# A change to a kernel

A Trainium2 kernel in raw Bass. Each change is traced through the code before it is run; then its result is given, and at the end why.

## The inputs

From the reference program:

~~~python
D_MODEL = 1024
BATCH = 1
SEQ = 256
DEPTH = 1
PLE_DIM = 256
EPS = 1e-6
SSD_HEADS = 16
SSD_HEAD_DIM = 64
SSD_INNER = SSD_HEADS * SSD_HEAD_DIM
SSD_GROUPS = 2
SSD_STATE = 64
SSD_CONV = 4
SSD_CHUNK = 128
SSD_CONV_CH = SSD_INNER + 2 * SSD_GROUPS * SSD_STATE
ATT_HEADS = 16
ATT_HEAD_DIM = 64
ATT_INNER = ATT_HEADS * ATT_HEAD_DIM
MOBA_BLOCK = 256
MOBA_TOPK = 3
MOBA_QCHUNK = 16
ROPE_THETA = 10000.0
IN_SPLITS = (SSD_INNER, SSD_CONV_CH, SSD_HEADS, ATT_INNER, ATT_INNER, ATT_INNER, D_MODEL, D_MODEL)
IN_WIDTH = 7440
N_GROUPS = 4
EXPERTS_PER_GROUP = 8
TOPK_IN_GROUP = 2
D_EXPERT = 256
DEPTH_2 = 4
N_MIXERS = 3
N_A_LAYERS = (DEPTH_2 + 2) // 3
N_B_LAYERS = (DEPTH_2 + 1) // 3
N_C_LAYERS = DEPTH_2 // 3
RMS_EPS = 1e-6
CONV_W = 3
NA_HEAD_DIM = 64
NA_HEADS = D_MODEL // NA_HEAD_DIM
GRID_W = 64
NA_MAX_ROWS = 8
NA_COLS = 16
NA_QCOLS = 16
NA_SPAN = NA_QCOLS + NA_COLS
HYENA_ORDER = 2
HYENA_BANDS = 16
HYENA_EMB = 1 + 2 * HYENA_BANDS
HYENA_FILTER_HIDDEN = 64
def setup_inputs(seed=0):
    out = dict(first_inputs(seed))
    for name, value in second_inputs(seed + 1).items():
        if name != "x":
            out[name + "_2"] = value
    return out
def setup_inputs(seed=0):
    import zlib
    import numpy as np
    out = dict(_drawn_inputs(seed))
    spreads = {}
    factors = {'b_router_group': 8.0,
     'ple_norm_w': 3.024,
     'b_q_norm_g_2': 8.0,
     'b_k_norm_g_2': 8.0,
     'b_rpb_2': 34.069,
     'c_short_b_2': 6.837,
     'c_f_b1_2': 8.0,
     'c_f_b2_2': 8.0,
     'c_f_freq_2': 8.0}
    for name, (base, spread) in spreads.items():
        noise = np.random.default_rng([zlib.crc32(name.encode()), seed]).standard_normal(out[name].shape)
        drawn = base * np.exp(spread * noise) if base else spread * noise
        out[name] = __import__('jax').numpy.asarray(drawn.astype(out[name].dtype))
    for name, factor in factors.items():
        out[name] = (out[name] * factor).astype(out[name].dtype)
    return out
~~~

## The kernel

This version passes the check below. Parts that the changes do not touch are left out, as marked.

~~~python
import math
from contextlib import ExitStack
import functools
import numpy as np
import concourse.bass as bass
from concourse import mybir
P = 128
SEQ, D = 256, 1024
TT = SEQ // P
KT = D // P
COLS = 256
RING = 3
# ... lines 13 to 33 left out
MIXER = ("x0 x1 x2 x3 x4 z0 z1 z2 z3 q0 k0 q1 k1 q2 k2 q3 k3 v0 v1 v2 v3 g0 g1 g2 g3 a0 a1 a2 a3 s0 s1 s2 s3").split()
STREAM = [("mixer", len(MIXER)), ("attn_out", 4), ("ple", 1), ("mix_out", 4),
          ("experts", 3 * EXPERTS), ("ple_gate", 4),
          ("a_c0", 4), ("a_u0", 4), ("a_b0", 4), ("a_out0", 4), ("ffn0", MLP_CHUNKS),
          ("b_q0", 1), ("b_k0", 1), ("b_q1", 1), ("b_k1", 1), ("b_q2", 1), ("b_k2", 1), ("b_q3", 1), ("b_k3", 1), ("b_v0", 1), ("b_v1", 1), ("b_v2", 1), ("b_v3", 1),
          ("na_out", 4), ("ffn1", MLP_CHUNKS),
          ("hy_v0", 1), ("hy_a0", 1), ("hy_v1", 1), ("hy_v2", 1), ("hy_a1", 1), ("hy_b0", 1), ("hy_v3", 1), ("hy_a2", 1), ("hy_b1", 1), ("hy_a3", 1), ("hy_b2", 1), ("hy_b3", 1),
          ("hy_out", 4), ("ffn2", MLP_CHUNKS),
          ("a_c1", 4), ("a_u1", 4), ("a_b1", 4), ("a_out1", 4), ("ffn3", MLP_CHUNKS)]
# ... lines 43 to 55 left out
X_STATES = ["input", "mix_out", "experts", "ple", "final", "a_out0", "ffn0", "na_out", "ffn1", "hy_out",
            "ffn2", "a_out1", "ffn3"]
OPERANDS = ["attn", "ssd", "attention", "merged", "moe", "ple", "mix0", "conv0", "ffn0", "mix1", "na",
            "ffn1", "mix2", "hyena", "ffn2", "mix3", "conv1", "ffn3"]
# ... lines 60 to 63 left out
for _i, _a, _b in ((0, "final", "a_out0"), (1, "ffn0", "na_out"), (2, "ffn1", "hy_out"), (3, "ffn2", "a_out1")):
# ... lines 65 to 68 left out
GATED = ["ffn0", "ffn1", "ffn2", "ffn3"]
SPREAD = [_o for _o, *_r in NORMS if _o not in ("moe", "ple")]
QUARTERED = ["experts", "final", "ffn0", "ffn1", "ffn2", "ffn3"]
# ... lines 72 to 74 left out
BEFORE = {"moe": "mix_out", "ple": "experts", "final": "ple_gate", "ffn0": "a_out0", "mix1": "ffn0",
          "ffn1": "na_out", "mix2": "ffn1", "ffn2": "hy_out", "mix3": "ffn2", "ffn3": "a_out1"}
# ... lines 77 to 140 left out
    at = theta * (np.arange(P)[:, None] + 0.5)
# ... lines 142 to 146 left out
class Chunk:
    def __init__(self, number, group=0):
        self.c = group * RING + number
        self.slot = number % RING
        self.turn = group + number // RING
        self.first = number < RING and isinstance(group, int)
        self.more = not (isinstance(group, int) and (number + RING * group + RING >= TOTAL or FIRST_EXPERT - RING <= self.c < FIRST_EXPERT + EXPERT_CHUNKS))
        self.used = self.c + 1 - (EXPERT_CHUNKS if number >= FIRST_EXPERT + EXPERT_CHUNKS else 0)
    def ahead(self):
        new = Chunk.__new__(Chunk)
        new.c, new.slot, new.turn, new.first, new.more = self.c + RING, self.slot, self.turn + 1, False, True
        return new
def expert_chunk(role, e, s):
    after = {"gate": -1, "up": 0, "down": 4}[role]
    if isinstance(e, int):
        step = 4 * e + s
        if step == 0 and role != "down":
            return Chunk(FIRST_EXPERT + (role == "up"))
        if step == STEPS - 1 and role == "down":
            return Chunk(FIRST_EXPERT + EXPERT_CHUNKS - 1)
        return Chunk(FIRST_EXPERT + after + 3 * step)
    return Chunk(FIRST_EXPERT + after + 3 * s, e * 4)
def expert_loop(eng):
    yield 0
    with eng.Fori(1, GROUP_EXPERTS - 1) as e:
        yield e
    yield GROUP_EXPERTS - 1
def last_chunk(name):
    return Chunk(sum(FIRST[name]) - 1)
def in_norm(name, j):
    return name in BEFORE.values() and isinstance(j, int) and j == FIRST[name][1] - 1
def chunks(eng, name):
    c0, n = FIRST[name]
    j = 0
    if c0 == 0:
        for j in range(RING):
            yield j, Chunk(j)
        j = RING
    groups = min(n - j, TOTAL - RING - c0 - j) // RING
    if groups > 1:
        with eng.Fori(0, groups) as g:
            for r in range(RING):
                yield g * RING + (j + r), Chunk(c0 + j + r, g)
        j += groups * RING
    for r in range(j, n):
        yield r, Chunk(c0 + r)
def mlp_peel(name):
    return {"ffn0": 1, "ffn1": 2, "ffn3": 1}.get(name, 0)
def mlp_rounds(eng, name):
    c0, n = FIRST[name]
    rounds = n // 3 - 1
    peel = mlp_peel(name)
    yield 0, c0 + 2, 0
    with eng.Fori(1, rounds - peel) as g:
        yield g, c0 + 2, g
    for i in range(rounds - peel, rounds):
        yield i, c0 + 2 + 3 * i, 0
class Chain:
    def __init__(self, eng, sem):
        self.eng, self.sem, self.count, self.extra = eng, sem, 0, 0
    def link(self, ins):
        self.count += 1
        ins.then_inc(self.sem, 1)
        self.eng.wait_ge(self.sem, self.extra + self.count)
    def begin(self, i, per_round):
        self.start, self.per_round = self.count, per_round
        self.extra = i * per_round
    def end(self, rounds):
        assert self.count - self.start == self.per_round, (self.count - self.start, self.per_round)
        self.count = self.start + rounds * self.per_round
        self.extra = 0
def flat(ap, n):
    dims = " ".join(f"d{i}" for i in range(len(ap.shape)))
    return ap.rearrange(f"{dims} -> ({dims})").rearrange("(r n) -> r n", n=n)
def build(nc, A, out):
    f32, f32r, i32, u32 = mybir.dt.float32, mybir.dt.float32r, mybir.dt.int32, mybir.dt.uint32
    ALU, ACT, AX = mybir.AluOpType, mybir.ActivationFunctionType, mybir.AxisListType
    SUB, ADD, MUL, POW = ALU.subtract, ALU.add, ALU.mult, ALU.pow
    ds = bass.ds
    ctx = ExitStack()
    with ctx:
        def sb(name, shape, dt=f32):
            return ctx.enter_context(nc.sbuf_tensor(name, shape, dt))
        def sem(name):
            return ctx.enter_context(nc.semaphore(name))
        raw = [sb(f"raw{i}", [P, CHUNK]) for i in range(RING)]
        ring_hi = sb("ring_hi", [P, RING, CHUNK], f32r)
# ... lines 234 to 250 left out
        def at(name, shape, offset, dt=f32):
            size = int(np.prod(shape[1:])) * 4
            assert offset + size <= limit, (name, offset + size, limit)
            return nc.alloc_sbuf_tensor_at(name, shape, dt, offset=work0 + offset)
        KB = 1024
# ... lines 256 to 305 left out
        rstd = at("rstd", [P, SEQ], 17 * KB)
        probs = [at(f"probs{u}", [P, 2, TRI], (87 + 3 * u) * KB) for u in range(2)]
        probs_t = [at(f"probs_t{u}", [P, 2, TRI], 100 * KB + 512 + 3 * u * KB) for u in range(2)]
        at_max = [at(f"at_max{u}", [P, 2, TT], 107 * KB + 512 + 96 * u) for u in range(2)]
        at_sum = [at(f"at_sum{u}", [P, 2, TT], 107 * KB + 512 + 96 * u + 32) for u in range(2)]
        at_inv = [at(f"at_inv{u}", [P, 2, TT], 107 * KB + 512 + 96 * u + 64) for u in range(2)]
        merge_t = at("merge_t", [P, 2, SEQ], 74 * KB)
        NA_SPANS = SEQ // GRID_W + 2
        NA_RUN = (NA_SPANS - 1) * (2 * NA_COLS - 1) + GRID_W
        na_bias = at("na_bias", [P, HEADS, NA_SPANS * GRID_W], 16 * KB)
        na_runs = at("na_runs", [P, HEADS, NA_RUN], 64 * KB)
        na_probs = [at(f"na_probs{b}", [P, 2, TT * SEQ], (40 + 4 * b) * KB) for b in range(2)]
        na_turned = [at(f"na_turned{b}", [P, 2, TT * SEQ], o * KB) for b, o in enumerate((58, 62, 66, 70, 74, 86))]
        q_square = at("q_square", [P, 2, SEQ], 102 * KB)
        k_square = at("k_square", [P, 2, SEQ], 104 * KB)
        headones = at("headones_sb", [P, P], 90 * KB)
        flip = at("flip_sb", [P, P], 91 * KB + 512)
        na_mask = at("na_mask_sb", [P, GRID_W], 90 * KB + 512)
        qk_gain = at("qk_gain", [P, 2], 90 * KB + 768)
        rate = at("rate", [P, KT // 2, 2, TT, 4], 106 * KB)
        rate_in = at("rate_in", [P, KT // 2, 2, TT, 4], 106 * KB + 256)
        na_max = [at(f"na_max{b}", [P, 2, TT], 91 * KB + 96 * b) for b in range(2)]
        na_sum = [at(f"na_sum{b}", [P, 2, TT], 91 * KB + 96 * b + 32) for b in range(2)]
        na_inv = [at(f"na_inv{b}", [P, 2, TT], 91 * KB + 96 * b + 64) for b in range(2)]
        own_hi = [at(f"own_hi{q}", [P, KT, P], (8 + 4 * q) * KB, f32r) for q in range(N_GROUPS - 1)]
        own_lo = [at(f"own_lo{q}", [P, KT, P], (20 + 4 * q) * KB, f32r) for q in range(N_GROUPS - 1)]
        y_hi = at("y_hi", [P, TT, D], 8 * KB, f32r)
        y_lo = at("y_lo", [P, TT, D], 16 * KB, f32r)
        ple_y = at("ple_y", [P, TT * D], 32 * KB)
        sets_hi = [ring_hi, at("second_hi", [P, RING, CHUNK], 60 * KB, f32r)]
        sets_lo = [ring_lo, at("second_lo", [P, RING, CHUNK], 84 * KB, f32r)]
        silu_g = at("silu_g", [P, 2 * SEQ], 40 * KB)
        silu_e = at("silu_e", [P, COLS], 40 * KB)
        hid_t = at("hid_t", [P, COLS], 42 * KB)
        hid = at("hid", [P, 2, SEQ], 42 * KB)
# ... lines 341 to 346 stand in the diff
        w_route = at("w_route", [P, KT, NL], T0)
        b_route = at("b_route", [P, NL], T0 + 1152)
        moe_gain = at("moe_gain", [P, KT], T0 + 1312)
        iota_slots = at("iota_slots_sb", [P, SEQ], T0 + 1376)
        before = at("before_sb", [P, P], T0 + 2400)
        ones_r = at("ones_r", [P, P], T0 + 2912, f32r)
        logits_f = at("logits_f", [NL, SEQ], 58 * KB + 512)
        before_r = at("before_r", [P, P], T0 + 3424, f32r)
        r_hi = at("r_hi", [P, KT, NL], T0 + 3936, f32r)
        r_lo = at("r_lo", [P, KT, NL], T0 + 5088, f32r)
        pick = at("pick", [P, TT, SEQ], 56 * KB + 512)
        pick_t = at("pick_t", [P, TT, SEQ], T0 + 2400, f32r)
        logits = at("logits", [P, TT, NL], R0 + 1344)
        assert T0 + 6240 <= 59 * KB + 256
        g_pad = at("g_pad", [P, TT, 8], R0 + 1664)
        g_top = at("g_top", [P, TT, 8], R0 + 1728)
        g_idx = at("g_idx", [P, TT, 8], R0 + 1792, u32)
        g_idxf = at("g_idxf", [P, TT], R0 + 1856)
        g_cols = at("g_cols", [P, TT, 3, N_GROUPS], 59 * KB + 512, f32r)
        g_hot = g_cols[:, :, 0, :].bitcast(f32)
        small_at = R0 + 3008
        def tiny(name, shape, dt=f32):
            nonlocal small_at
            here, small_at = small_at, small_at + -(-int(np.prod(shape[1:])) * 4 // 32) * 32
            assert small_at <= T0
            return at(name, shape, here, dt)
        g_pos, pos = tiny("g_pos", [P, TT, N_GROUPS]), tiny("pos", [P, TT])
        g_fit, g_split = tiny("g_fit", [P, N_GROUPS]), tiny("g_split", [P, 1])
        g_next, g_wrap = tiny("g_next", [P, N_GROUPS]), tiny("g_wrap", [P, N_GROUPS])
        g_order, g_side = tiny("g_order", [P, N_GROUPS]), tiny("g_side", [P, N_GROUPS])
        order_i = tiny("order_i", [P, 2 * N_GROUPS], i32)
        tok_w, slot_w = tiny("tok_w", [P, TT, 10]), tiny("slot_w", [P, TT, 10])
        slot_in, part_w = tiny("slot_in", [P, TT, N_GROUPS]), tiny("part_w", [P, TT, N_GROUPS - 1, 9])
        visit_w = tiny("visit_w", [P, VISITS, 9])
        g_neg = at("g_neg", [P, TT], R0 + 1952)
# ... lines 382 to 441 left out
        chunk_used = sem("chunk_used")
# ... lines 443 to 453 left out
        silu_ready, banks_read, hid_ready = sem("silu_ready"), sem("banks_read"), sem("hid_ready")
# ... lines 455 to 501 left out
        def parts_of(operand):
            if operand in ("ssd", "attention"):
                return (ssd_hi, ssd_lo) if operand == "ssd" else (attn_hi, attn_lo)
            return (g_hi, g_lo) if operand in ("merged", "mix0", "ffn0", "na", "hyena", "mix3", "ffn3") else (h_hi, h_lo)
# ... lines 506 to 550 left out
        def _(sp):
# ... lines 552 to 556 left out
            def load_cols(name, w, first_col, after=()):
                view = w.rearrange("(k p) n -> p k n", p=P)
                for j, s in chunks(sp, name):
                    load(s, view[:, :, ds(j * COLS + first_col, COLS)], KT)
                    if isinstance(j, int) and j in after:
# ... lines 562 to 576 left out
            def load_mlp(name, gate, up, down, after_first=None):
# ... lines 578 to 580 left out
                for i, c, g in mlp_rounds(sp, name):
# ... lines 582 to 584 left out
                    if isinstance(i, int) and i == 0 and after_first:
# ... lines 586 to 713 left out
            for q, (t, m) in enumerate(QUARTERS):
                sp.wait_ge(x_quarter, 4 * QUARTERED.index("ffn3") + q + 1)
# ... lines 716 to 720 left out
        def _(pe):
            def wait_parts(s):
                pe.wait_ge(lo_ready, s.c + 1)
            def product_f(s, operand, first, between={}, bank=None):
                bank = pair(s.slot) if bank is None else bank
                hi = w_hi[s.slot][:, :].rearrange("p (k n) -> p k n", k=KT)
                lo = w_lo[s.slot][:, :].rearrange("p (k n) -> p k n", k=KT)
# ... lines 728 to 732 left out
                for n, (a, k) in enumerate(order):
# ... lines 734 to 737 left out
                    for w, h in ((hi, h_h), (hi, h_l), (lo, h_h)):
                        last = pe.matmul(bank[:, a, :], w[:, k, a * P:(a + 1) * P], h[:, k, :],
                                         start=(k == 0 and w is hi and h is h_h and (a == 0 or not first)),
                                         stop=(k == KT - 1 and w is lo), skip_group_check=first)
                last.then_inc(chunk_used, 1)
            def product_t(s, operand, first, between={}, bank=None):
                bank = pair(s.slot) if bank is None else bank
                hi = w_hi[s.slot][:, :].rearrange("p (k n) -> p k n", k=KT)
                lo = w_lo[s.slot][:, :].rearrange("p (k n) -> p k n", k=KT)
                h_h, h_l = parts_of(operand)
                for t in range(TT):
                    for k in range(KT):
# ... lines 750 to 753 left out
                        for h, w in ((h_h, hi), (h_h, lo), (h_l, hi)):
                            last = pe.matmul(bank[:, t, :], h[:, k, t * P:(t + 1) * P], w[:, k, :],
                                             start=(k == 0 and w is hi and h is h_h),
                                             stop=(k == KT - 1 and h is h_l))
                last.then_inc(chunk_used, 1)
            def project(name, product, operand, after=()):
                slot = None
                for j, s in chunks(pe, name):
                    slot = s.slot if slot is None else slot
                    wait_parts(s)
                    if isinstance(j, int) and DRAINED[name] + j < RING:
# ... lines 765 to 768 left out
                    if isinstance(j, int) and j in after:
# ... lines 770 to 816 left out
            def steps_product():
                pe.wait_ge(dt_step, 1)
                for k in range(KT):
                    for w, h in ((w_dt_hi, h_hi), (w_dt_hi, h_lo), (w_dt_lo, h_hi)):
                        last = pe.matmul(misc[0:HEADS, 0:SEQ], w[:, k, :], h[:, k, :], start=(k == 0 and w is w_dt_hi and h is h_hi),
                                         stop=(k == KT - 1 and w is w_dt_lo))
# ... lines 823 to 929 left out
            def attn_out_terms(j, q):
                s = Chunk(FIRST["attn_out"][0] + j)
                hi = w_hi[s.slot][:, :].rearrange("p (k n) -> p k n", k=KT)
                lo = w_lo[s.slot][:, :].rearrange("p (k n) -> p k n", k=KT)
# ... lines 934 to 936 left out
                for k in (2 * q, 2 * q + 1):
                    wait_operand("attention", k)
                    for a in range(2):
                        for w, h in ((hi, attn_hi), (hi, attn_lo), (lo, attn_hi)):
                            last = pe.matmul(out_bank(j)[:, a, :], w[:, k, a * P:(a + 1) * P], h[:, k, :],
                                             start=(k == 0 and a == 0 and w is hi and h is attn_hi),
                                             stop=(k == KT - 1 and w is lo), skip_group_check=True)
                if q == 3:
                    last.then_inc(chunk_used, 1)
# ... lines 946 to 994 left out
                rotate_chunk(6)
                project_mx(27, {1: lambda: score_pair(1)})
                score_pair(2)
                turn_pair(0)
                project_mx(28, {2: lambda: (score_pair(3), sum_squares(1), turn_pair(1)), 3: lambda: score_pair(4)})
                project_mx(29,
                           {1: lambda: (values_of_pair(0), turn_pair(2), values_of_pair(1)),
                            2: lambda: (rotate_chunk(7), values_of_pair(2), score_pair(5))})
                turn_pair(3)
                project_mx(30)
                project_mx(31, {2: lambda: (turn_pair(4), score_pair(6), turn_pair(5), values_of_pair(3), score_pair(7))})
                project_mx(32, {1: lambda: values_of_pair(4), 2: lambda: (values_of_pair(5), turn_pair(6))})
                attn_out_terms(1, 0)
                attn_out_terms(0, 0)
                attn_out_terms(0, 1)
                turn_pair(7)
                values_of_pair(6)
                attn_out_terms(1, 1)
                attn_out_terms(0, 2)
                values_of_pair(7)
                attn_out_terms(1, 2)
                attn_out_terms(0, 3)
                attn_out_terms(1, 3)
            def down(s, start, stop):
                hi = w_hi[s.slot][:, :].rearrange("p (k n) -> p k n", k=2)
                lo = w_lo[s.slot][:, :].rearrange("p (k n) -> p k n", k=2)
                for k, t in [(k, t) for k in range(2) for t in range(TT)]:
                    for h, w in ((hid_hi, hi), (hid_hi, lo), (hid_lo, hi)):
                        for m in range(2):
                            last = pe.matmul(acc[:, 2 * t + m, :], h[:, k, t * P:(t + 1) * P],
                                             w[:, k, m * HALF:(m + 1) * HALF],
                                             start=(start and k == 0 and h is hid_hi and w is hi),
                                             stop=(stop and k == 1 and h is hid_lo), skip_group_check=True)
                last.then_inc(chunk_used, 1)
            def down_last(s, after):
                hi = w_hi[s.slot][:, :].rearrange("p (k n) -> p k n", k=2)
# ... lines 1031 to 1040 stand in the diff
                if after:
                    turn(after, 1)
                    turn(after, 2, (0,))
                    turn(after, 2, (1,))
                    turn(after, 3)
            def mlp(name, operand, after, beside=()):
                c0, n = FIRST[name]
                base = ROUNDS[name]
                for r in range(2):
                    wait_parts(Chunk(c0 + r))
                    product_f(Chunk(c0 + r), operand, r == 0)
                    if r == 0:
                        spread_inv(operand)
                for i, c, g in mlp_rounds(pe, name):
                    wait_parts(Chunk(c, g))
                    pe.wait_ge(gate_scaled, i + (base + 1))
                    product_f(Chunk(c, g), operand, False)
                    wait_parts(Chunk(c + 1, g))
                    pe.wait_ge(banks_read, i + (base + 1))
                    product_f(Chunk(c + 1, g), operand, False)
                    wait_parts(Chunk(c + 2, g))
                    pe.wait_ge(hid_ready, i + (base + 1))
                    down(Chunk(c + 2, g), isinstance(i, int) and i == 0, False)
                    if isinstance(i, int) and i in beside:
                        beside[i]()
                wait_parts(Chunk(c0 + n - 1))
                pe.wait_ge(hid_ready, base + n // 3)
                down_last(Chunk(c0 + n - 1), after)
            def turn_p():
                pe.wait_ge(p_loaded, 16)
                for a in range(2):
                    for t in range(TT):
                        last = pe.transpose(misc[:, a * SEQ + t * P:a * SEQ + (t + 1) * P],
                                            p_t[:, t, a * P:(a + 1) * P], ident[:, :])
                last.then_inc(p_turned_ple, 1)
            def ple():
# ... lines 1077 to 1079 left out
                hi = w_hi[s.slot][:, :].rearrange("p (k n) -> p k n", k=2)
                lo = w_lo[s.slot][:, :].rearrange("p (k n) -> p k n", k=2)
                for t in range(TT):
                    for m in range(2):
                        for k in range(2):
                            for h, w in ((p_hi, hi), (p_hi, lo), (p_lo, hi)):
                                last = pe.matmul(acc[:, 2 * t + m, :], h[:, k, t * P:(t + 1) * P],
                                                 w[:, k, m * HALF:(m + 1) * HALF],
                                                 start=(k == 0 and h is p_hi and w is hi), stop=(k == 1 and h is p_lo))
                last.then_inc(chunk_used, 1)
            def route():
                for k in range(KT):
                    wait_operand("moe", k)
                    for w, h in ((r_hi, h_hi), (r_hi, h_lo), (r_lo, h_hi)):
                        last = pe.matmul(misc[0:NL, 0:SEQ], w[:, k, :], h[:, k, :],
                                         start=(k == 0 and w is r_hi and h is h_hi), stop=(k == KT - 1 and w is r_lo))
# ... lines 1096 to 1131 left out
            def experts():
# ... lines 1133 to 1143 left out
                def down_visit(e, v, i):
# ... lines 1145 to 1148 left out
                    hi = sets_hi[s % 2][:, 2, :].rearrange("p (k n) -> p k n", k=2)
                    lo = sets_lo[s % 2][:, 2, :].rearrange("p (k n) -> p k n", k=2)
                    first = isinstance(e, int) and e == 0 and v < 2
                    final = isinstance(e, int) and e == GROUP_EXPERTS - 1 and v == VISITS - 1
                    for m in range(2):
# ... lines 1154 to 1157 left out
                        for k in range(2):
                            for h, w in ((hid_hi, hi), (hid_hi, lo), (hid_lo, hi)):
                                last = pe.matmul(bank, h[:, k, 0:P], w[:, k, m * HALF:(m + 1) * HALF],
                                                 start=(first and k == 0 and h is hid_hi and w is hi),
                                                 stop=(k == 1 and h is hid_lo), skip_group_check=True)
# ... lines 1163 to 1167 left out
                for e in expert_loop(pe):
                    for v in range(VISITS):
                        s, i = max(v - 1, 0), e * VISITS + v
                        if v == 0 and not isinstance(e, int):
# ... lines 1172 to 1175 left out
                        if v >= 2 and isinstance(e, int) and e == 0:
                            pe.wait_ge(o_hi_ready, v - 1)
                            pe.wait_ge(o_lo_ready, v - 1)
                        for k in range(KT):
# ... lines 1180 to 1182 left out
                            hi, lo = sets_hi[s % 2][:, 0:2, cols], sets_lo[s % 2][:, 0:2, cols]
# ... lines 1184 to 1187 left out
                            for h, w in ((h_h, hi), (h_h, lo), (h_l, hi)):
                                last = pe.matmul(pair(v % RING), h, w, start=(k == 0 and h is h_h and w is hi),
                                                 stop=(k == KT - 1 and h is h_l))
# ... lines 1191 to 1196 left out
            def unsort(after):
                for q, (t, m) in enumerate(QUARTERS):
                    pe.wait_ge(y_low, 2 * m + 2)
                    for s in range(TT):
                        for y in (y_hi, y_lo):
                            last = pe.matmul(unsorted_bank(q), pick_t[:, s, t * P:(t + 1) * P],
                                             y[:, s, m * HALF:(m + 1) * HALF], start=(s == 0 and y is y_hi),
                                             stop=(s == 1 and y is y_lo))
# ... lines 1205 to 1269 left out
            def na_out():
                c0 = FIRST["na_out"][0]
                def terms(s, ks):
                    hi = w_hi[s.slot][:, :].rearrange("p (k n) -> p k n", k=KT)
                    lo = w_lo[s.slot][:, :].rearrange("p (k n) -> p k n", k=KT)
                    for k in ks:
                        wait_operand("na", k)
                        for t in range(TT):
                            for h, w in ((g_hi, hi), (g_hi, lo), (g_lo, hi)):
                                last = pe.matmul(pair(s.slot)[:, t, :], h[:, k, t * P:(t + 1) * P], w[:, k, :],
                                                 start=(k == 0 and t == 0 and w is hi and h is g_hi),
                                                 stop=(k == KT - 1 and h is g_lo), skip_group_check=True)
# ... lines 1282 to 1290 left out
                for j in range(2):
                    terms(Chunk(c0 + j), (KT - 2, KT - 1)).then_inc(chunk_used, 1)
                for j in (2, 3):
                    turn("ffn1", j - 2)
                    begin(j)
                    product_t(Chunk(c0 + j), "na", False)
                turn("ffn1", 2)
                turn("ffn1", 3)
# ... lines 1299 to 1402 left out
            def out_terms(j, q):
                s = Chunk(FIRST["hy_out"][0] + j)
                hi = w_hi[s.slot][:, :].rearrange("p (k n) -> p k n", k=KT)
                lo = w_lo[s.slot][:, :].rearrange("p (k n) -> p k n", k=KT)
# ... lines 1407 to 1412 left out
                for k in (2 * q, 2 * q + 1):
                    wait_operand("hyena", k)
                    for t in range(TT):
                        for h, w in ((g_hi, hi), (g_hi, lo), (g_lo, hi)):
                            last = pe.matmul(pair(s.slot)[:, t, :], h[:, k, t * P:(t + 1) * P], w[:, k, :],
                                             start=(k == 0 and t == 0 and w is hi and h is g_hi),
                                             stop=(k == KT - 1 and h is g_lo), skip_group_check=True)
                if q == 3:
                    last.then_inc(chunk_used, 1)
            def hy_out():
                turn("ffn2", 0)
                out_terms(2, 3)
                turn("ffn2", 1)
# ... lines 1426 to 1429 left out
                turn("ffn2", 2)
                turn("ffn2", 3)
# ... lines 1432 to 1492 left out
            project("a_out0", product_t, "conv0", turns("ffn0"))
            mlp("ffn0", "ffn0", "mix1")
            neighborhood()
            na_out()
            mlp("ffn1", "ffn1", "mix2", {8: lambda: filter_layer(0), 9: lambda: filter_layer(1)})
            hyena()
            hy_out()
            mlp("ffn2", "ffn2", "mix3")
# ... lines 1501 to 1503 left out
            project("a_out1", product_t, "conv1", turns("ffn3"))
            mlp("ffn3", "ffn3", None)
        @block.gpsimd
        def _(pool):
# ... lines 1508 to 1525 left out
            for operand in SQUARED[1:]:
# ... lines 1527 to 1533 left out
                if operand == "ffn0":
                    pool.wait_ge(late_tables, 16 * LATE_DMAS)
                    pool.wait_ge(bias_loaded, 16 * 4)
                    for h in range(0, HEADS, 2):
# ... lines 1538 to 1540 left out
                        pool.wait_ge(hid_ready, ROUNDS["ffn0"] + h // 2 + 2)
# ... lines 1542 to 1544 left out
        def _(act):
            def part(s):
                if s.more:
                    act.wait_ge(chunk_used, s.used)
                    high(s.ahead())
# ... lines 1550 to 1552 left out
            def parts(name, after=(), urgent=False):
                for j, s in chunks(act, name):
                    if urgent and isinstance(j, int) and j in after:
# ... lines 1556 to 1558 left out
                    if not urgent and isinstance(j, int) and j in after:
# ... lines 1560 to 1589 left out
            def silu_gate(base, i):
                act.wait_ge(gate_scaled, i + (base + 1))
                if not (isinstance(i, int) and base + i == 0):
                    act.wait_ge(banks_read, i + base)
                act.activation(silu_g[:, :], gate_in[:, :, :].rearrange("p a n -> p (a n)"), ACT.Silu).then_inc(silu_ready, 1)
            def parts_mlp(name, beside=()):
# ... lines 1596 to 1600 left out
                for i, c, g in mlp_rounds(act, name):
# ... lines 1602 to 1604 left out
                    if isinstance(i, int) and i in beside:
# ... lines 1606 to 1812 left out
            act.wait_ge(chunk_used, FIRST_EXPERT)
# ... lines 1814 to 1829 left out
            def high_hid(i):
                act.wait_ge(hid_turned, i + 1)
                act.activation(hid_hi[:, :, 0:P], misc[:, 0:SEQ].rearrange("p (a n) -> p a n", a=2), ACT.Copy).then_inc(hid_high, 1)
            act.wait_ge(visit_ready, 1)
            for e in expert_loop(act):
                for v in range(VISITS):
                    s, i = max(v - 1, 0), e * VISITS + v
                    early = isinstance(e, int) and e == 0
# ... lines 1838 to 1845 left out
                    if v and not (isinstance(e, int) and e * N_GROUPS + s + 2 >= STEPS):
# ... lines 1847 to 1858 left out
            for j, s in chunks(act, "ple_gate"):
                act.wait_ge(chunk_used, s.used)
# ... lines 1861 to 1875 left out
            parts("a_out0", norm_columns("ffn0"))
            parts_mlp("ffn0")
# ... lines 1878 to 1944 left out
            parts("na_out", norm_columns("ffn1"))
            parts_mlp("ffn1", {8: lambda: filter_sine(0), 9: lambda: filter_sine(1)})
# ... lines 1947 to 2037 left out
            parts("hy_out", norm_columns("ffn2"))
            parts_mlp("ffn2")
# ... lines 2040 to 2043 left out
            parts("a_out1", norm_columns("ffn3"))
            parts_mlp("ffn3")
        @block.vector
        def _(dve):
            chain = Chain(dve, dve_chain)
            link = chain.link
            def part(s):
                if s.more:
                    low(s.ahead())
            def low(n):
                dve.wait_ge(hi_ready, n.c + 1)
                dve.tensor_tensor(w_lo[n.slot][:, :], raw[n.slot][:, :], w_hi[n.slot][:, :].bitcast(f32), SUB)\
                    .then_inc(lo_ready, 1)
            def drain(name, read, after=(), urgent=False):
                for j, s in chunks(dve, name):
                    dve.wait_ge(chunk_used, s.used)
                    read(j, pair(s.slot), s).then_inc(drained, 1)
                    if urgent and isinstance(j, int) and j in after:
# ... lines 2062 to 2064 left out
                    if not urgent and isinstance(j, int) and j in after:
# ... lines 2066 to 2081 left out
            def low_turned(operand, kk):
                n = NORM_OF[operand]
                for a in range(2):
                    k = 2 * kk + a
                    dve.wait_ge(fhi_ready, n * KT + 2 * kk + 2)
                    last = dve.scalar_tensor_tensor(out=parts_of(operand)[1][:, k, :], in0=turn_bank(operand, kk)[:, a, :],
                                                    scalar=gain_of(operand, k),
                                                    in1=parts_of(operand)[0][:, k, :].bitcast(f32),
                                                    op0=MUL, op1=SUB)
# ... lines 2091 to 2110 left out
            def finish_quarter(name, q):
# ... lines 2112 to 2115 left out
                else:
                    dve.wait_ge(chunk_used, last_chunk(name).used)
                dve.tensor_tensor(xs, xs, acc[:, 2 * t + m, :], ADD).then_inc(x_quarter, 1)
            def split_h(src, tiles=KT):
                link(dve.tensor_copy(h_hi[:, 0:tiles, :], src))
                link(dve.tensor_tensor(h_lo[:, 0:tiles, :], src, h_hi[:, 0:tiles, :].bitcast(f32), SUB))
# ... lines 2122 to 2131 left out
            def drain_mx(c):
                kind, j, bank = MIXER[c][0], int(MIXER[c][1]), mx_bank(c)
                dve.wait_ge(chunk_used, c + 1)
# ... lines 2135 to 2149 left out
            def split_w_dt():
                dve.wait_ge(mixer_tables, MIXER_DMAS * 16)
                link(dve.tensor_copy(w_dt_hi[:, :, :], w_dt[:, :, :]))
                dve.tensor_tensor(w_dt_lo[:, :, :], w_dt[:, :, :], w_dt_hi[:, :, :].bitcast(f32), SUB).then_inc(dt_step, 1)
# ... lines 2154 to 2220 left out
            def gaps(i):
# ... lines 2222 to 2227 left out
                for h in range(2):
                    for t, (a, b, q0) in enumerate(((0, SEQ, 0), (SEQ, TRI, P))):
                        last = dve.tensor_scalar(decay[u][:, h, a:b], acc[:, u, h * SEQ + q0:(h + 1) * SEQ],
                                                 cum_t[:, t, 2 * i + h:2 * i + h + 1], 0.0, SUB, ALU.min)
# ... lines 2232 to 2256 left out
            def low_group(g):
                dve.wait_ge(y_squared, 3 * g + 3)
                tiles = slice(4 * g, 4 * g + 4)
                dve.tensor_tensor(ssd_lo[:, tiles, :], pj[:, tiles, :], ssd_hi[:, tiles, :].bitcast(f32), SUB).then_inc(y_normed, 1)
# ... lines 2261 to 2296 left out
            def low_of_pair(i):
                dve.wait_ge(o_hi, i + 1)
                dve.tensor_tensor(attn_lo[:, i, :], misc[:, 0:SEQ], attn_hi[:, i, :].bitcast(f32), SUB).then_inc(o_read, 1)
# ... lines 2300 to 2474 left out
                return dve.tensor_tensor(pj[:, ds(j * 2, 2), :], pj[:, ds(j * 2, 2), :], merge_t[:, :, :], ADD)
            def split_merged(j):
                tiles = slice(2 * j, 2 * j + 2)
                dve.wait_ge(drained, DRAINED["attn_out"] + j + 1)
                link(dve.tensor_copy(g_hi[:, tiles, :], pj[:, tiles, :]))
                dve.tensor_tensor(g_lo[:, tiles, :], pj[:, tiles, :], g_hi[:, tiles, :].bitcast(f32), SUB).then_inc(m_split, 1)
            def split_p():
                dve.wait_ge(p_split, 1)
                dve.tensor_tensor(p_lo[:, :, :], misc[:, :].rearrange("p (a n) -> p a n", a=2), p_hi[:, :, :].bitcast(f32), SUB)\
                    .then_inc(p_low, 1)
            drain("attn_out", lambda j, bank, s: merge(j, out_bank(j), s), {0: lambda: split_merged(0), 1: lambda: split_merged(1),
                                      2: lambda: (split_merged(2), split_p()), 3: lambda: split_merged(3)}, urgent=True)
            signal(h_ready)
            part(Chunk(FIRST["ple"][0]))
            dve.wait_ge(router_tables, 16 * ROUTER_DMAS)
            link(dve.tensor_copy(r_hi[:, :, :], w_route[:, :, :]))
            link(dve.tensor_tensor(r_lo[:, :, :], w_route[:, :, :], r_hi[:, :, :].bitcast(f32), SUB))
            link(dve.tensor_copy(ones_r[:, :], ones[:, :]))
            link(dve.tensor_copy(before_r[:, :], before[:, :]))
            drain_x("mix_out", "moe")
            def gated(name, beside=(), weighted=False):
                c0, n = FIRST[name]
                base = ROUNDS[name]
                def scale_gate(i, c):
                    dve.wait_ge(chunk_used, c.used)
                    dve.wait_ge(silu_ready, i + base)
                    dve.tensor_tensor(gate_in[:, :, :], pair(c.slot), over_tokens(inv_b), MUL).then_inc(gate_scaled, 1)
                def product(i, c):
                    dve.wait_ge(silu_ready, i + (base + 1))
                    if not weighted:
                        g = silu_g[:, :].rearrange("p (a n) -> p a n", a=2)
                        link(dve.tensor_tensor(g, g, over_tokens(inv_b), MUL))
                    dve.wait_ge(hid_ready, i + base)
                    dve.wait_ge(chunk_used, c.used)
                    dve.tensor_tensor(hid[:, :, :], silu_g[:, :].rearrange("p (a n) -> p a n", a=2), pair(c.slot), MUL)\
                        .then_inc(banks_read, 1)
# ... lines 2511 to 2519 stand in the diff
                part(Chunk(c0 + 1))
                split(0)
                rounds = n // 3 - 1
                looped = rounds - 1 - mlp_peel(name)
                for i, c, g in mlp_rounds(dve, name):
                    if g is i and not isinstance(i, int):
                        chain.begin(i - 1, 2)
# ... lines 2527 to 2535 stand in the diff
                    if isinstance(i, int) and i in beside:
                        beside[i]()
            def short_conv(layer):
                cols = ROW["a_conv_w_2"] + layer * 3 * KT
                def rest(j):
                    tiles = slice(2 * j, 2 * j + 2)
                    for m in (2 * j, 2 * j + 1):
                        dve.wait_ge(a_first, layer * KT + m + 1)
                        dve.scalar_tensor_tensor(out=acv[:, m, 1:], in0=cu[:, m, 0:SEQ - 1], scalar=params[:, cols + m:cols + m + 1],
                                                 in1=acv[:, m, 1:], op0=MUL, op1=ADD).then_inc(a_taps, 1)
                    for k, m in enumerate((2 * j, 2 * j + 1)):
                        dve.wait_ge(a_taps, 2 * KT * layer + 4 * j + k + 1)
                        w = cols + 2 * KT + m
                        dve.scalar_tensor_tensor(out=acv[:, m, 0:SEQ - 1], in0=cu[:, m, 1:], scalar=params[:, w:w + 1],
                                                 in1=acv[:, m, 0:SEQ - 1], op0=MUL, op1=ADD).then_inc(a_taps, 1)
                    dve.wait_ge(a_taps, 2 * KT * layer + 4 * j + 4)
                    link(dve.tensor_tensor(acv[:, tiles, :], acv[:, tiles, :], over_tokens(inv_b), MUL))
                def split(j):
                    tiles = slice(2 * j, 2 * j + 2)
                    dve.wait_ge(drained, DRAINED[f"a_b{layer}"] + j + 1)
                    link(dve.tensor_copy(h_hi[:, tiles, :], acv[:, tiles, :]))
                    dve.tensor_tensor(h_lo[:, tiles, :], acv[:, tiles, :], h_hi[:, tiles, :].bitcast(f32), SUB).then_inc(a_split, 1)
                    if j == KT // 2 - 1:
                        signal(h_ready)
                drain(f"a_u{layer}", lambda j, bank, s: dve.tensor_tensor(
                    cu[:, 2 * j:2 * j + 2, :], bank, pj[:, KT + 2 * j:KT + 2 * j + 2, :], MUL),
                      {j: lambda j=j: rest(j) for j in range(KT // 2)}, urgent=True)
                drain(f"a_b{layer}", lambda j, bank, s: dve.tensor_tensor(
                    acv[:, 2 * j:2 * j + 2, :], bank, acv[:, 2 * j:2 * j + 2, :], MUL),
                      {j: lambda j=j: split(j) for j in range(KT // 2)}, urgent=True)
            def filter_angle(layer):
                dve.wait_ge(hyena_tables, 16 * HYENA_DMAS)
                dve.wait_ge(f_summed, layer + 1)
                link(dve.tensor_scalar(f_hid[:, :], misc[:, layer * SEQ:(layer + 1) * SEQ], (f_b1, f_b2)[layer][:, 0:1],
                                       f_freq[:, 0:1], ADD, MUL))
# ... lines 2571 to 2601 left out
            link(dve.tensor_tensor(g_order[:, :], g_next[:, :], g_wrap[:, :], SUB))
# ... lines 2603 to 2619 left out
            dve.tensor_tensor(e_gap[:, :], e_top[:, :, 1], e_top[:, :, 0], SUB).then_inc(gaps_e, 1)
# ... lines 2621 to 2640 left out
            def low_to(c, dst, hi):
                dve.wait_ge(hi_ready, c.c + 1)
                dve.tensor_tensor(dst, raw[c.slot][:, :], hi.bitcast(f32), SUB).then_inc(lo_ready, 1)
# ... lines 2644 to 2647 left out
            def low_sorted(kk):
                dve.wait_ge(sorted_hi, 2 * kk + 2)
                for k in (2 * kk, 2 * kk + 1):
                    last = dve.scalar_tensor_tensor(out=h_lo[:, k, :], in0=pair_of(acc[:, kk, :])[:, k % 2, :],
                                                    scalar=moe_gain[:, k:k + 1], in1=h_hi[:, k, :].bitcast(f32), op0=MUL, op1=SUB)
# ... lines 2653 to 2675 left out
            def low_hid(i):
                dve.wait_ge(hid_high, i + 1)
                dve.tensor_tensor(hid_lo[:, :, 0:P], misc[:, 0:SEQ].rearrange("p (a n) -> p a n", a=2),
                                  hid_hi[:, :, 0:P].bitcast(f32), SUB).then_inc(hid_low, 1)
            dve.wait_ge(visit_ready, 1)
            for e in expert_loop(dve):
                for v in range(VISITS):
                    s, i = max(v - 1, 0), e * VISITS + v
                    if not (isinstance(e, int) and e == 0 and v == 0):
# ... lines 2685 to 2688 left out
                    weight = visit_w[:, v, e:e + 1] if isinstance(e, int) else \
# ... lines 2690 to 2692 left out
                    if v and not (isinstance(e, int) and e * N_GROUPS + s + 2 >= STEPS):
# ... lines 2694 to 2696 left out
            for m in range(2):
                for t in range(TT):
                    dve.wait_ge(y_high, 2 * m + t + 1)
                    cols = slice(m * HALF, (m + 1) * HALF)
                    dve.tensor_tensor(y_lo[:, t, cols], acc[:, 2 * t + m, :], y_hi[:, t, cols].bitcast(f32), SUB).then_inc(y_low, 1)
# ... lines 2702 to 2734 left out
            drain_x("a_out0", "ffn0")
            spread("ffn0")
            gated("ffn0")
# ... lines 2738 to 2742 left out
            def drain_na(name, read):
                s = Chunk(FIRST[name][0])
                dve.wait_ge(chunk_used, s.used)
# ... lines 2746 to 2794 left out
            def out_low(j):
                dve.wait_ge(mixed_high, j + 1)
                tiles = slice(2 * j, 2 * j + 2)
                dve.tensor_tensor(g_lo[:, tiles, :], pair_of(misc[:, :]), g_hi[:, tiles, :].bitcast(f32), SUB).then_inc(mixed_low, 1)
# ... lines 2799 to 2850 left out
            drain_x("na_out", "ffn1")
            spread("ffn1")
            gated("ffn1", {8: lambda: (join_ways(), filter_angle(0)), 9: lambda: filter_angle(1)})
            norm_quarters("mix2")
            spread("mix2")
            def drain_hy(name):
                c = FIRST[name][0] - HY_FIRST
                dve.wait_ge(chunk_used, last_chunk(name).used)
# ... lines 2859 to 2882 left out
            def keep_h(j, part):
# ... lines 2884 to 2888 left out
                dve.tensor_tensor(hs[j][:, 2 * part + 1, :], first, second, SUB).then_inc(h_kept, 1)
# ... lines 2890 to 2900 left out
            def fold(i):
# ... lines 2902 to 2910 left out
                dve.tensor_tensor(u_f[:, 1, :, :], low, high, SUB).then_inc(u_folded, 1)
            def product(i):
# ... lines 2913 to 2923 left out
                link(dve.tensor_tensor(ys[:, 0, :, :], ys[:, 0, :, :], z_t[:, :, :], SUB))
                link(dve.tensor_tensor(z_t[:, :, :], u_q, re, MUL))
                dve.tensor_tensor(ys[:, 1, :, :], ys[:, 1, :, :], z_t[:, :, :], ADD).then_inc(ys_ready, 1)
            def gated_z(i):
# ... lines 2928 to 2934 left out
                link(dve.tensor_tensor(z_t[:, :, P:SEQ][:, :, ::-1], z_t[:, :, 0:P], halves[:, :, 1, :], SUB))
# ... lines 2936 to 2945 left out
            def out_lows(j):
                dve.wait_ge(mixed_high, KT // 2 + j + 1)
                tiles = slice(2 * j, 2 * j + 2)
                dve.tensor_tensor(g_lo[:, tiles, :], hv[:, tiles, :], g_hi[:, tiles, :].bitcast(f32), SUB).then_inc(mixed_low, 1)
# ... lines 2950 to 3037 left out
            drain_x("hy_out", "ffn2")
            spread("ffn2")
            gated("ffn2")
# ... lines 3041 to 3045 left out
            drain_x("a_out1", "ffn3")
            spread("ffn3")
            gated("ffn3")
            for q in range(len(QUARTERS)):
                finish_quarter("ffn3", q)
# ... lines 3051 to 3055 left out
    for part in (TWO_PI_1, TWO_PI_2, TWO_PI_3):
        link(dve.scalar_tensor_tensor(out=angle, in0=k, scalar=-part, in1=angle, op0=ALU.mult, op1=ALU.add))
# ... lines 3058 to 3079 left out
~~~

## The check

Each version is built for the chip and then run in the instruction-level simulator with its race detector on. The run must end, and the outputs must be finite and agree with the reference within bounds. A version can fail by a data race, a semaphore race, a deadlock, NaN or inf, wrong values, a read of memory that it has not written, or a refusal by the build. The simulator fills memory that was never written with NaN and refuses most reads of bytes that still belong to an earlier tile.

## Change 1, to the kernel above

~~~diff
--- before.py
+++ after.py
@@ -341,6 +341,8 @@
         gate_in = at("gate_in", [P, 2, SEQ], 102 * KB)
         hid_hi = at("hid_hi", [P, 2, SEQ], 44 * KB, f32r)
         hid_lo = at("hid_lo", [P, 2, SEQ], 46 * KB, f32r)
+        end_hi = at("end_hi", [P, 2, SEQ], 8 * KB, f32r)
+        end_lo = at("end_lo", [P, 2, SEQ], 10 * KB, f32r)
         R0 = 48 * KB
         NL = N_GROUPS + EXPERTS
         T0 = 52 * KB
@@ -1031,10 +1033,10 @@
                 lo = w_lo[s.slot][:, :].rearrange("p (k n) -> p k n", k=2)
                 for q, (t, m) in enumerate(QUARTERS):
                     for k in range(2):
-                        for h, w in ((hid_hi, hi), (hid_hi, lo), (hid_lo, hi)):
+                        for h, w in ((end_hi, hi), (end_hi, lo), (end_lo, hi)):
                             last = pe.matmul(acc[:, 2 * t + m, :], h[:, k, t * P:(t + 1) * P],
                                              w[:, k, m * HALF:(m + 1) * HALF], start=False,
-                                             stop=(k == 1 and h is hid_lo), skip_group_check=True)
+                                             stop=(k == 1 and h is end_lo), skip_group_check=True)
                     last.then_inc(chunk_used if q == 3 else acc_done, 1)
                     if q == 2 and after:
                         turn(after, 0)
@@ -2511,9 +2513,9 @@
                     dve.wait_ge(banks_read, i + (base + 1))
                     if weighted:
                         link(dve.tensor_tensor(hid[:, :, :], hid[:, :, :], comb[:, ds(i, 1), :].to_broadcast([P, 2, SEQ]), MUL))
-                def split(i):
-                    link(dve.tensor_copy(hid_hi[:, :, :], hid[:, :, :]))
-                    dve.tensor_tensor(hid_lo[:, :, :], hid[:, :, :], hid_hi[:, :, :].bitcast(f32), SUB).then_inc(hid_ready, 1)
+                def split(i, hi=hid_hi, lo=hid_lo):
+                    link(dve.tensor_copy(hi[:, :, :], hid[:, :, :]))
+                    dve.tensor_tensor(lo[:, :, :], hid[:, :, :], hi[:, :, :].bitcast(f32), SUB).then_inc(hid_ready, 1)
                 scale_gate(0, Chunk(c0))
                 part(Chunk(c0))
                 product(0, Chunk(c0 + 1))
@@ -2527,9 +2529,13 @@
                     scale_gate(i + 1, Chunk(c, g))
                     part(Chunk(c, g))
                     product(i + 1, Chunk(c + 1, g))
-                    part(Chunk(c + 1, g))
-                    dve.wait_ge(chunk_used, Chunk(c + 2, g).used)
-                    split(i + 1)
+                    if isinstance(i, int) and i == rounds - 1:
+                        split(i + 1, end_hi, end_lo)
+                        part(Chunk(c + 1, g))
+                    else:
+                        part(Chunk(c + 1, g))
+                        dve.wait_ge(chunk_used, Chunk(c + 2, g).used)
+                        split(i + 1)
                     part(Chunk(c + 2, g))
                     if g is i and not isinstance(i, int):
                         chain.end(looped)
~~~

### Trace

1. The diff, hunk by hunk.
 - Allocation: adds `end_hi` at work offset 8 KB and `end_lo` at 10 KB, each `[P, 2, SEQ]` f32r. Each takes 2·256·4 = 2048 bytes per partition, so together they span 8 to 12 KB.
 - `down_last` (PE): the stationary operands change from `hid_hi`/`hid_lo` to `end_hi`/`end_lo`, and `stop` is keyed on `end_lo`. PSUM `acc`, `chunk_used` and `acc_done` are unchanged.
 - `split` (DVE): gains `hi` and `lo` parameters that default to the old buffers. `hid_ready` is still incremented once.
 - `gated` round body: when `isinstance(i, int) and i == rounds - 1`, it splits into the end buffers before `part(Chunk(c + 1, g))` and drops the `chunk_used` wait for chunk c+2. Otherwise the old body runs.

2. Space and operand legality. 12 KB lies far below offsets already in use, such as `gate_in` at 102 KB, so `at` does not assert. Both tensors are f32r, like `hid_hi`. The copy and the subtract run on VectorE between SBUF operands, and TensorE reads SBUF f32r as before. The views `h[:, k, t * P:(t + 1) * P]` have the same shape, with partitions on dim 0. No refusal appears here.

3. Who else uses bytes 8 to 12 KB? Among the printed allocations, `own_hi0` covers 8 to 12 KB and `y_hi` covers 8 to 16 KB. Both belong to the experts phase, which precedes ffn0. `na_bias` starts at 16 KB, above the new pair. Lines 256 to 305 and 382 to 441 are left out, so any further tenant, such as a hyena buffer, is not known.

4. Is the removed wait needed in the last round? It kept `hid_hi` and `hid_lo` from being overwritten while `down(Chunk(c + 2, g), ...)` still read them. With the end buffers as the destination, that hazard is gone for this split. `hid` itself is touched only by DVE: `product` waits `hid_ready, i + base`, which is the completion of the previous split, before rewriting it. The copy into the end buffer is followed by `link`, so the subtract sees it.

5. Does any later DVE write rely on the dropped wait? `part(Chunk(c + 2, g))` calls `low(s.ahead())`, which writes `w_lo` in chunk c+2's slot. `low` waits `hi_ready, n.c + 1`. ACT's `part` runs `act.wait_ge(chunk_used, s.used)` before `high(s.ahead())`, so `hi_ready` at that value already carries the completion of `down`. The slot is protected through ACT.

6. Could the swapped order deadlock? In a static last round, `split` waits on nothing but its own link. The following `part(Chunk(c + 1, g))` waits for ACT's high part, which depends on `chunk_used` for c+1 and a load. PE's `down` for c+2 waits `hid_ready, i + (base + 1)`, already given by the previous split. No cycle forms.

7. Do the chain counts hold? The loop body is marked with `chain.begin(i - 1, 2)`: one link in `product` and one in `split`. In the dynamic body `isinstance(i, int)` is false, so only the else branch is emitted, giving two links. In a static last round the end split also has one link. `chain.end(looped)` stays consistent.

8. Which names reach the new branch? `mlp_rounds` yields a static 0, then `Fori(1, rounds - peel)` with a register index, then `range(rounds - peel, rounds)` as ints. `mlp_peel` returns `{"ffn0": 1, "ffn1": 2, "ffn3": 1}.get(name, 0)`.
 - ffn0 and ffn3, peel 1: the loop covers 1 to rounds − 2, and the static tail is rounds − 1. The branch is taken and the end buffers are written.
 - ffn1, peel 2: the static tail is rounds − 2 and rounds − 1, and the branch is taken at the last. `beside` keys 8 and 9 fit a two-round static tail with rounds = 10.
 - ffn2: the name is absent from the dictionary, so peel is 0. The loop is `Fori(1, rounds)`, and `range(rounds, rounds)` is empty.

9. Running ffn2 with rounds = 10 for concreteness:
 - The first trip has i = 0, static. 0 == 9 is false, so `split(1)` goes to `hid_hi`/`hid_lo`.
 - A middle trip such as 5 is emitted from the loop body with a register i, so it goes to `hid_hi`/`hid_lo`.
 - The last trip, 9, is the same emitted body. `isinstance(i, int)` is false, so `split(i + 1)` again writes `hid_hi`/`hid_lo`.
 
 No ffn2 instruction writes `end_hi` or `end_lo`. The guard assumes a peeled last round that this MLP does not have.

10. What does ffn2's `down_last` read? `mlp("ffn2", "ffn2", "mix3")` ends with `pe.wait_ge(hid_ready, base + n // 3)` and then `down_last(Chunk(c0 + n - 1), after)`. The wait is met by the looped split: 1 from `split(0)` plus 10 from the rounds gives 11 = n // 3. The matmuls then use `(end_hi, hi), (end_hi, lo), (end_lo, hi)` unconditionally. Those bytes hold ffn1's last hidden block, or whatever hyena data was later placed there. The true last block sits unread in `hid_hi`/`hid_lo`.

11. How does that show? The bytes were written by ffn1's static last round, so they are not unwritten memory and need not be NaN. That write precedes the read by a whole mixer with waits between DVE and PE: ffn1's `down_last` waited on it through `hid_ready`. The stale read is therefore ordered. No wait is missing on this path, and nothing hangs. `acc` accumulates a product of a foreign activation block with ffn2's last down weights. That replaces a full 256-wide hidden slice for all 256 tokens, and the sum enters x, then mix3 and ffn3.

12. Remaining place: `turn(after, 0)` at q == 2 comes before the q == 3 matmuls that read the end pair. If the `after` operand shared bytes 8 to 12 KB, a race could arise. The placement of `g_hi` and `h_hi` is not printed, so this stays open and carries little weight.

13. Weighing. The static-tail MLPs ffn0, ffn1 and ffn3 hold together on the printed lines. ffn2 is wrong on every schedule, since its last hidden block goes to one buffer pair while its last down product reads another. The forecast is a run that ends with finite but wrong outputs. A race from an unprinted alias is the lesser possibility.

Verdict before the run: it gives wrong values (chance of passing: 4 in 100).

### Result

The version read memory that it had not written, or went out of bounds.

~~~text
RuntimeError: Attempt to read data for sbuf tensor end_hi_154 (id: 128) accessed memory that's potentially conflicting with
  - hx_212 (line 254, 
~~~

## Trying a fix

Steps 9 and 10 found this fault. The message, cut after `line 254`, names the buffer `down_last` reads, `end_hi_154`, and `hx_212`, likely the later hyena tenant of those bytes. A repair must give `ffn2` a static last round that writes the end pair.

~~~diff
--- before.py
+++ after.py
@@ -192,5 +192,5 @@
         yield r, Chunk(c0 + r)
 def mlp_peel(name):
-    return {"ffn0": 1, "ffn1": 2, "ffn3": 1}.get(name, 0)
+    return {"ffn0": 1, "ffn1": 2, "ffn2": 1, "ffn3": 1}.get(name, 0)
 def mlp_rounds(eng, name):
     c0, n = FIRST[name]
~~~

All printed users take their rounds from `mlp_rounds`, so the last round of `ffn2` becomes static on each engine and its split fills the end pair before `down_last`. The `looped` count drops by one with the loop, and the peeled round adds its own two links. Left-out uses of the peel and a left-out tenant of 8 to 12 KB, such as the `mix3` operand, remain risks, but smaller ones. Chance of passing: 83 in 100.

The patched version passed the check.

The run confirms that peeling `ffn2` lets the check pass; the patched version was not run on a chip. The patch cures the fault and keeps the whole change, giving up only the looped form of `ffn2`'s last round. "A repair must give `ffn2` a static last round" is too strong: `down_last` could read `hid_hi` and `hid_lo` for `ffn2`. The message names `hx_212` as conflicting with the end pair; that it is a hyena buffer was a guess at left-out lines.

## Why change 1 failed

The deciding rule is the stated check's: most reads of bytes that still belong to another tile are refused, as this one was, before any output is compared. Before the change, `split` and `down_last` named the same pair, `hid_hi` and `hid_lo`, in every MLP, so for the pair that `down_last` reads it made no difference whether a last round was static or looped. By the code, a chip would be harmed as well: it would multiply foreign bytes by ffn2's last down weights.

The trace in hindsight. Steps 8 to 10 found the cause. Step 11 went wrong in classifying it: "The bytes were written by ffn1's static last round, so they are not unwritten memory and need not be NaN." It tested only NaN and ordering, and skipped the other half of the stated check, which "refuses most reads of bytes that still belong to an earlier tile". Step 10 had itself allowed "whatever hyena data was later placed there", and step 3 had left later tenants of 8 to 12 KB open.

The printed code calls `hyena()` between `mlp("ffn1", ...)` and `mlp("ffn2", ...)`, and `at` gives hand-chosen, overlapping offsets. A reuse there was thus a live possibility, to be ranked as a refused read ahead of wrong values, though the placement of `hx` is not printed. Step 13 inherits the error.

Step 12's open question about `turn(after, 0)` was no finding; the patched version keeps those lines and passes.

To carry over. When a split is redirected to new buffers only under a static-index guard, list for every caller whether that iteration is emitted statically. If one caller reads without writing, it uses stale or foreign bytes and the change is wrong. To forecast how the check reports it, ask whether another tensor took those bytes in between, because then the checker refuses most reads before any value is compared.
